# A change to a kernel

A Trainium2 kernel in raw Bass. Each change is traced through the code before it is run; then its result is given, and at the end why.

## The inputs

From the reference program:

~~~python
D_MODEL = 1024
BATCH = 1
SEQ = 512
DEPTH = 2
HEAD_DIM = 64
N_HEADS = D_MODEL // HEAD_DIM
ATTN_DIM = N_HEADS * HEAD_DIM
D_FF = 256 * ((8 * D_MODEL // 3 + 255) // 256)
ROPE_THETA = 10000.0
RMS_EPS = 1e-6
N_A_LAYERS = DEPTH // 2
N_B_LAYERS = DEPTH - N_A_LAYERS
MOBA_BLOCK = 256
MOBA_TOPK = 3
MOBA_Q_CHUNK = 16
DILATED_BRANCHES = ((128, 1), (512, 4), (2048, 16))
N_BRANCHES = len(DILATED_BRANCHES)
N_SUBLAYERS = 3
kernel_name = "yoco_moba_longnet_macaron_adaln"
_drawn_inputs = setup_inputs
def setup_inputs(seed: int = 0) -> dict:
    key = jax.random.key(seed)
    ks = jax.random.split(key, 17)
    D, F = D_MODEL, D_FF
    def w(k, shape, fan_in, gain=1.0):
        return jax.random.normal(k, shape, jnp.float32) * (gain * fan_in ** -0.5)
    def norm_gain(k, shape):
        return 1.0 + 0.05 * jax.random.normal(k, shape, jnp.float32)
    return {
        "x": jax.random.normal(ks[0], (BATCH, SEQ, D), jnp.float32),
        "c": jax.random.normal(ks[1], (BATCH, D), jnp.float32),
        "ada_w": w(ks[2], (DEPTH, D, N_SUBLAYERS * 3 * D), D, 0.5),
        "ada_b": 0.02 * jax.random.normal(ks[3], (DEPTH, N_SUBLAYERS * 3 * D), jnp.float32),
        "norm_g": norm_gain(ks[4], (DEPTH, N_SUBLAYERS, D)),
        "ffn_w_gate": w(ks[5], (DEPTH, 2, D, F), D),
        "ffn_w_up": w(ks[6], (DEPTH, 2, D, F), D),
        "ffn_w_down": w(ks[7], (DEPTH, 2, F, D), F),
        "moba_w_qkv": w(ks[8], (N_A_LAYERS, D, 3 * ATTN_DIM), D),
        "moba_w_o": w(ks[9], (N_A_LAYERS, ATTN_DIM, D), ATTN_DIM),
        "kv_ada_w": w(ks[10], (D, 2 * D), D, 0.5),
        "kv_ada_b": 0.02 * jax.random.normal(ks[11], (2 * D,), jnp.float32),
        "kv_norm_g": norm_gain(ks[12], (D,)),
        "kv_w": w(ks[13], (D, N_BRANCHES * 2 * ATTN_DIM), D),
        "dil_w_q": w(ks[14], (N_B_LAYERS, D, N_BRANCHES * ATTN_DIM), D),
        "dil_w_o": w(ks[15], (N_B_LAYERS, ATTN_DIM, D), ATTN_DIM),
        "final_g": norm_gain(ks[16], (D,)),
    }
def setup_inputs(seed=0):
    import zlib
    import numpy as np
    out = dict(_drawn_inputs(seed))
    spreads = {}
    factors = {'ada_b': 2.789, 'norm_g': 3.48, 'kv_ada_b': 8.0, 'kv_norm_g': 8.0}
    for name, (base, spread) in spreads.items():
        noise = np.random.default_rng([zlib.crc32(name.encode()), seed]).standard_normal(out[name].shape)
        drawn = base * np.exp(spread * noise) if base else spread * noise
        out[name] = __import__('jax').numpy.asarray(drawn.astype(out[name].dtype))
    for name, factor in factors.items():
        out[name] = (out[name] * factor).astype(out[name].dtype)
    return out
~~~

## The kernel

This version passes the check below. Parts that the changes do not touch are left out, as marked.

~~~python
from contextlib import ExitStack
import numpy as np
import concourse.bass as bass
from concourse import mybir
F32 = mybir.dt.float32
F32R = mybir.dt.float32r
BF16 = mybir.dt.bfloat16
ALU = mybir.AluOpType
ACT = mybir.ActivationFunctionType
P = 128
D = 1024
S = 512
F = 2816
HEADS = 16
HD = 64
# ... lines 16 to 18 left out
TT = S // P
G = HEADS // 4
HALF = HD // 2
NB = 3
UNIT = 1024
PAIR = 256
# ... lines 25 to 45 left out
FIRST_COLS = 2 * P
# ... lines 47 to 60 left out
STEPS, EARLY, PRE = 16, 4, 6
# ... lines 62 to 67 left out
READ_OUT = {"mixA": {1: ((0, 0),), 2: ((0, 1),), 7: ((1, 0),), 8: ((1, 1),), 15: ((2, 0), (2, 1))},
# ... lines 69 to 72 left out
OUT_K = 6
OUT_N = OUT_K * P
# ... lines 75 to 85 left out
TAIL_BANK = {"woA": (0, 1, 2, 3, 4, 6, 5, 0), "woB": (0, 1, 2, 4, 5, 6, 7, 0)}
# ... lines 87 to 89 left out
def build(nc, x_t, c_col, ada_first, ada, ada_bias, gains, gate_up, down, mixa_w, kv_w, mixb_w, cos_t, sin_t,
          mask_a, mask_b, ident_in, out):
    with ExitStack() as ctx:
        def sem(name):
            return ctx.enter_context(nc.semaphore(name))
        def sb(stack, name, shape, dt=F32):
            return stack.enter_context(nc.sbuf_tensor(name, shape, dt))
# ... lines 97 to 104 left out
        ident = sb(ctx, "ident", [P, P])
# ... lines 106 to 133 left out
        with ExitStack() as mixer_space:
            cos = sb(mixer_space, "cos", [P, S])
            sin = sb(mixer_space, "sin", [P, S])
            rotated = sb(mixer_space, "rotated", [P, 2, S])
            rot_st = sb(mixer_space, "rot_st", [P, 2, 2, S], F32R)
            v_out = sb(mixer_space, "v_out", [P, 4, TT, 2, HD], F32R)
            q_st = sb(mixer_space, "q_st", [P, 2, NB, S], F32R)
            k_hi = sb(mixer_space, "k_hi", [P, 2, NB, S], F32R)
# ... lines 142 to 149 stand in the diff
            m_b = sb(mixer_space, "m_b", [P, TT, 6 * P], BF16)
            negmax = sb(mixer_space, "negmax", [P, 2])
            denom = sb(mixer_space, "denom", [P, 4])
            rdenom = sb(mixer_space, "rdenom", [P, 2])
        ps = ctx.enter_context(nc.psum_tensor("ps", [P, 8, 512], F32))
        flat = ps[:].rearrange("p b n -> p (b n)")
        rb = ps[:, 4, :]
        stat = ps[:, 5, 0:TT]
        first_ps = [ps[:, (6, 7, 5)[k % 3], 0:2] for k in range(KT)]
        ada_ps = flat[:, 6 * 512:6 * 512 + ADA_W]
# ... lines 160 to 165 stand in the diff
            return nc.dram_tensor(name, shape, F32, kind="Internal").ap()
        dram_q = {"A": scratch("qa", (G, 1, 2, 2, P, S)), "B": scratch("qb", (G, NB, 2, 2, P, S))}
        dram_k = {"A": scratch("ka", (G, 1, 2, 2, P, S)), "B": scratch("kb", (G, NB, 2, 2, P, S))}
        dram_v = {"A": scratch("va", (G, 1, 4, P, TT * 2 * HD)), "B": scratch("vb", (G, NB, 4, P, TT * 2 * HD))}
        w_landed = [sem("w_landed0"), sem("w_landed1")]
        w_hi_done = sem("w_hi_done")
# ... lines 172 to 197 left out
        q_direct = sem("q_direct")
        q_landed, k_landed, v_landed = sem("q_landed"), sem("k_landed"), sem("v_landed")
        rot_hi_done, rot_lo_done = sem("rot_hi_done"), sem("rot_lo_done")
        v_hi_done = sem("v_hi_done")
        rb_kept_done = sem("rb_kept_done")
        s_done, negmax_done, exp_done = sem("s_done"), sem("negmax_done"), sem("exp_done")
# ... lines 204 to 209 stand in the diff
        h_read = sem("h_read")
        y_done, out_stored = sem("y_done"), sem("out_stored")
        carrier = sem("carrier")
        def classes(ap):
            return ap.rearrange("p (c l) -> p c l", c=4)
        def by_class(ap):
            return ap.rearrange("p (l c) -> p c l", c=4)
        def h_count(name):
            order = ("ffn0", "mixA", "woA", "ffn1", "kv", "ffn2", "mixB", "woB", "ffn3")
# ... lines 219 to 221 left out
        def groups(eng, is_a, group):
# ... lines 223 to 226 left out
        def w_dma(sp, u, slot, src, first=False):
# ... lines 228 to 231 left out
        def w_split_hi(act, u, slot, n=UNIT, first=False):
# ... lines 233 to 235 left out
            nc.scalar.copy(w_hi[:, slot, 0:n], w_raw[:, slot, 0:n]).then_inc(w_hi_done, 1)
# ... lines 237 to 244 left out
        def pe_k_tile(bank, slot, k4, in_hi, in_lo, k, last_k):
            for j in range(2):
                cols = slice(k4 * PAIR + j * P, k4 * PAIR + (j + 1) * P)
                mm = three_passes(ps[:, bank + j, :], w_hi[:, slot, cols], w_lo[:, slot, cols],
                                  in_hi[:, k, :], in_lo[:, k, :], k == 0, k == last_k)
            return mm
        def pe_k_tile_v(bank, slot, k4, k, last_k, in_hi=h_hi, in_lo=h_lo):
            cols = slice(k4 * PAIR, (k4 + 1) * PAIR)
            for t in range(TT):
                o = ps[:, bank + t // 2, (t % 2) * PAIR:(t % 2 + 1) * PAIR]
                tokens = slice(t * P, (t + 1) * P)
                mm = three_passes(o, in_hi[:, k, tokens], in_lo[:, k, tokens],
# ... lines 257 to 264 left out
        def pe_first_stats(pe):
            pe.wait_ge(sq_taken, KT - 1)
            for t in range(TT):
                mm = nc.tensor.matmul(stat[:, t:t + 1], tmp[:, 2, t * P:(t + 1) * P], ones[:, 0:1],
                                      start=True, stop=True)
            mm.then_inc(stat_done, 1)
        def pe_first_col(pe, k):
            if k in FIRST_ON_PE:
                pe.wait_ge(first_landed[2 * k + 1], 16)
                for half in range(2):
                    for r in range(FIRST_ROWS):
                        cols = slice(r * FIRST_COLS + half * P, r * FIRST_COLS + (half + 1) * P)
# ... lines 277 to 280 left out
            for v in range(2 * k, 2 * k + (1 if k in FIRST_ON_PE else 2)):
                for half in range(2):
                    mm = nc.tensor.matmul(first_ps[k][:, half:half + 1],
                                          ada0[:, v, half * P:(half + 1) * P], ones[:, 0:1],
                                          start=k not in FIRST_ON_PE and v % 2 == 0 and half == 0, stop=True, skip_group_check=True)
            mm.then_inc(col_summed, 1)
            if k == KT - 1:
                pe.sem_inc(ada_summed, 2)
        def pe_first_pairs(pe):
            for k in range(KT):
# ... lines 291 to 296 left out
                for pair in range(2):
                    for half in range(2):
                        c = (2 * pair + k % 2) * PAIR + half * P
                        mm = three_passes(ps[:, 2 * pair + half, :], w_hi[:, j % 2, c:c + P],
                                          w_lo[:, j % 2, c:c + P], h_hi[:, k, :], h_lo[:, k, :],
                                          k == 0, k == KT - 1)
                    if k == KT - 1 and pair == 0:
                        mm.then_inc(first_pair, 1)
                if k % 2 == 1:
                    mm.then_inc(unit_used, 1)
                if k + 2 < KT:
                    pe_first_col(pe, k + 2)
        def pe_stats(pe, r, name=None):
# ... lines 310 to 315 left out
            for t in range(TT):
                mm = nc.tensor.matmul(stat[:, t:t + 1], tmp[:, 2, t * P:(t + 1) * P], ones[:, 0:1],
                                      start=True, stop=True)
            mm.then_inc(stat_done, 1)
# ... lines 320 to 326 left out
        def pe_ada_sum(pe, block):
            pe.wait_ge(ada_added, adds_before(block) + KT)
            pe.wait_ge(mod_ready, block)
            for n in range(KT):
                cols = slice(n * P, (n + 1) * P)
                mm = nc.tensor.transpose(ada_ps[:, cols], ada_acc[:, cols], ident[:])
            mm.then_inc(ada_summed, 1)
        def pe_pair(pe, u0, pair, bank, ks, in_hi, in_lo, k_ready=None, between=None):
            last_k, k = sum(ks) - 1, 0
            for j, kn in enumerate(ks):
# ... lines 337 to 339 left out
                for k4 in range(kn):
                    if k_ready is not None:
                        k_ready(pe, k)
                    mm = pe_k_tile(bank, j % 2, k4, in_hi, in_lo, k, last_k)
                    k += 1
                mm.then_inc(unit_used, 1)
# ... lines 346 to 389 left out
        def pe_out_part(pe, name, part):
            tile, ks = part
            if ks[0] == 0:
                out_unit_ready(pe, name, tile)
                if tile < 3:
                    pe.wait_ge(pair_free, PAIR0[name] + (1 if tile < (2 if name == "woA" else 1) else 2))
                else:
                    pe.wait_ge(part_added, (0 if name == "woA" else KT) + tile - 2)
            for k in ks:
                if tile == 0 and k < OUT_BY_POOL:
                    pe.wait_ge(out_in_low, (0 if name == "woA" else OUT_BY_POOL) + k + 1)
                elif tile == 0:
                    pe.wait_ge(h_lo_done, h_count(name) + k + 1)
                cols = slice(k * P, (k + 1) * P)
                mm = three_passes(ps[:, tile % 3, :], w_hi[:, tile % 2, cols], w_lo[:, tile % 2, cols],
                                  h_hi[:, k, :], h_lo[:, k, :], k == 0, k == OUT_K - 1)
            if ks[-1] == OUT_K - 1:
                mm.then_inc(unit_used, 1)
        def pe_out_tail(pe, name, tile, k):
            slot, c = tile // 4, (tile % 4 * 2 + k - OUT_K) * P
            if k == OUT_K:
                if tile % 4 == 0:
                    out_unit_ready(pe, name, 8 + slot)
                if tile == 0:
                    pe.wait_ge(h_lo_done, h_count(name) + OUT_K + 1)
                scored = G * STEPS * (1 if name == "woA" else 2)
                if tile < 3:
# ... lines 417 to 424 stand in the diff
                    pe.wait_ge(o_done, scored)
            elif tile == 0:
                pe.wait_ge(h_lo_done, h_count(name) + KT)
            mm = three_passes(ps[:, TAIL_BANK[name][tile], :], w_hi[:, slot, c:c + P], w_lo[:, slot, c:c + P],
                              h_hi[:, k, :], h_lo[:, k, :], k == OUT_K, k == KT - 1)
            if k == KT - 1:
                mm.then_inc(unit_used if tile % 4 == 3 else tile_done, 1)
        def pe_kv(pe):
# ... lines 433 to 436 left out
            with pe.Fori(0, G * NB // 2) as i:
                pe_pair(pe, i * 8 + u0, i * 4 + p0 - 2, 0, FULL_KS, kv_h_hi, kv_h_lo, h_ready)
                pe_pair(pe, i * 8 + u0 + 2, i * 4 + p0 - 1, 2, FULL_KS, kv_h_hi, kv_h_lo)
                for j in range(4):
# ... lines 441 to 444 left out
                    for k in (2 * j, 2 * j + 1):
                        cols = slice(k % 2 * 2 * PAIR, (k % 2 + 1) * 2 * PAIR)
                        for t in range(TT):
                            tokens = slice(t * P, (t + 1) * P)
                            mm = three_passes(ps[:, V_BANK + t, :], kv_h_hi[:, k, tokens], kv_h_lo[:, k, tokens],
                                              w_hi[:, j % 2, cols], w_lo[:, j % 2, cols], k == 0, k == KT - 1)
                    mm.then_inc(unit_used, 1)
        def pe_mixer(pe, name):
            layer = name[-1]
            is_a = layer == "A"
            nb = 1 if is_a else NB
            u0, p0, h0 = UNIT0[name], PAIR0[name], h_count(name)
            st0, hd0 = (0, 0) if is_a else (STEPS * G, HEADS)
            def tiles(s):
                return s % 4 + 1 if is_a else 6
            def substep(g, n):
# ... lines 461 to 464 left out
                if is_a:
# ... lines 466 to 470 left out
                    if pair == 2:
                        mm = pe_k_tile_v(bank, unit % 2, k % 4, k, KT - 1)
                    else:
                        mm = pe_k_tile(bank, unit % 2, k % 4, h_hi, h_lo, k, KT - 1)
                else:
                    if n % 4 == 0:
                        pe.wait_ge(pair_free, g * 3 + p0 + pair + (1 if unit in (0, 2, 4) else 2))
                    for j in range(2):
                        kt = 2 * (n % 4) + j
                        cols = slice(kt * P, (kt + 1) * P)
                        if n < 4:
                            pe.wait_ge(h_lo_done, h0 + kt + 1)
                        mm = three_passes(ps[:, unit % 3, :], w_hi[:, unit % 2, cols],
                                          w_lo[:, unit % 2, cols], h_hi[:, kt, :], h_lo[:, kt, :],
                                          kt == 0, kt == KT - 1)
                if n % 4 == 3:
                    mm.then_inc(unit_used, 1)
                elif n > 20 - 1 and not is_a and isinstance(g, int) and g == G - 1:
                    mm.then_inc(h_read, 1)
            def score(a, s):
                sl, i = (s // 4) % 2, s % 4
                if i == 0:
                    pe.wait_ge(k_landed, a * 512 + 128 * (hd0 + s // 4) + 128)
                    pe.wait_ge(q_landed, a * 256 + 64 * (hd0 + s // 4) + 64)
                    if s == 0 and not is_a:
                        pe.wait_ge(q_direct, a * 64 + 64)
                if s >= 1:
                    pe.wait_ge(negmax_done, a * STEPS + st0 + s)
                tile, past = slice(i * P, (i + 1) * P), slice(0, (i + 1) * P)
                if is_a:
                    qs = [q_st[:, sl, 0, tile]]
                    keys = [(k_hi[:, sl, 0, past], k_lo[:, sl, 0, past], scores[:, past])]
                else:
                    keys = [(k_hi[:, sl, 0, :], k_lo[:, sl, 0, :], scores[:, 0:4 * P])]
                    for b in (1, 2):
                        keys.append((k_hi[:, sl, b, tile], k_lo[:, sl, b, tile],
                                     scores[:, (3 + b) * P:(4 + b) * P]))
                    qs = [q_st[:, sl, b, tile] for b in range(NB)]
                for q, (kh, kl, o) in zip(qs, keys):
                    nc.tensor.matmul(o, q, kh, start=True, stop=False)
                    mm = nc.tensor.matmul(o, q, kl, start=False, stop=True)
                mm.then_inc(s_done, 1)
            def transpose_p(a, s):
                st = a * STEPS + st0 + s
                pe.wait_ge(exp_done, st + 1)
                if s >= 1:
                    pe.wait_ge(pt_lo_done, st)
                for n in range(tiles(s)):
                    mm = nc.tensor.transpose(pt_ps[:, n * P:(n + 1) * P], probs[:, s % 2, n * P:(n + 1) * P],
# ... lines 520 to 531 stand in the diff
                for n in range(tiles(s)):
# ... lines 533 to 543 stand in the diff
                                             o_rows[:, t, hp * P:(hp + 1) * P], ident[:])
                mm.then_inc(ot_done, 1)
            def group(g, a, following):
                if a is None:
                    for n in range(24):
                        substep(g, n)
# ... lines 550 to 552 left out
                wo = "wo" + layer
                def early(n):
                    if following is not None:
                        substep(following, n)
                    else:
                        pe_out_part(pe, wo, OUT_AHEAD[n])
# ... lines 559 to 564 left out
                for s in range(STEPS):
                    subs = steps.get(s, ()) if gemm else ()
                    score(a, s)
                    if s == (12 if is_a else 11):
                        transpose_o(a, 0)
                    if s == 15:
# ... lines 571 to 576 stand in the diff
                        substep(g, n)
# ... lines 578 to 591 stand in the diff
            wo, a = "wo" + layer, G - 1
            for s in range(STEPS):
                subs = OUT_SUBSTEPS.get(s, ())
                score(a, s)
                if s == (12 if is_a else 11):
                    transpose_o(a, 0)
                for part in subs[:1]:
# ... lines 599 to 604 stand in the diff
                    pe_out_part(pe, wo, part)
                if s == 15:
                    pe_out_tail(pe, wo, 2, OUT_K)
# ... lines 608 to 620 stand in the diff
            for k in (OUT_K, KT - 1):
                pe_out_tail(pe, wo, KT - 1, k)
        def ada_dma(sp, block, k, first=False):
            slot = k % ADA_SLOTS
            if not first:
                sp.wait_ge(ada_added, adds_before(block) + k - ADA_SLOTS + 1)
            sp.dma_start(ada_raw[:, slot, :], ada[block, k]).then_inc(ada_landed[slot], 16)
        def ada_add(dve, block, k):
# ... lines 629 to 636 left out
            else:
                dve.wait_ge(ada_added, adds_before(block) + k)
                nc.vector.scalar_tensor_tensor(out=ada_acc[:], in0=ada_raw[:, slot, :],
                                               scalar=c_act[:, k:k + 1], in1=ada_acc[:],
                                               op0=ALU.mult, op1=ALU.add).then_inc(ada_added, 1)
# ... lines 642 to 649 left out
        def first_add(dve, chunk, rows):
# ... lines 651 to 654 left out
            for r in rows:
                for v in FIRST_CHUNKS[chunk]:
# ... lines 657 to 659 left out
                    else:
                        dve.wait_ge(ada_added, n - 1)
                        nc.vector.scalar_tensor_tensor(out=acc, in0=ada0[:, v, r * FIRST_COLS:(r + 1) * FIRST_COLS],
                                                       scalar=c_act[:, row:row + 1], in1=acc,
                                                       op0=ALU.mult, op1=ALU.add).then_inc(ada_added, 1)
                    n += 1
        def first_mod(dve, k):
            dve.wait_ge(col_summed, k + 1)
            nc.vector.tensor_tensor(mod[:, 0, k:k + 1], first_ps[k][:, 0:1], mod_bias[:, 0, k:k + 1],
                                    ALU.add).then_inc(col_stored, 1)
# ... lines 670 to 673 left out
        def mod_store(dve, block):
            dve.wait_ge(ada_summed, block + 1)
            nc.vector.tensor_reduce(mod_sum[:], ada_ps.rearrange("p (n l) -> p n l", n=KT),
                                    mybir.AxisListType.X, ALU.add).then_inc(lanes_summed, 1)
            dve.wait_ge(lanes_summed, block - 1)
            at = slice(block, block + 1) if isinstance(block, int) else bass.ds(block, 1)
            nc.vector.tensor_tensor(mod[:, at, :], mod_sum[:].rearrange("p (o n) -> p o n", o=1),
                                    mod_bias[:, at, :], ALU.add).then_inc(mod_ready, 1)
# ... lines 682 to 720 left out
        def dve_first(dve):
# ... lines 722 to 728 left out
            def low(k):
                dve.wait_ge(h_hi_done, k + 1)
                nc.vector.scalar_tensor_tensor(out=h_lo[:, k, :], in0=tmp[:, 3 + k % 2, :],
                                               scalar=mod[:, 0, k:k + 1], in1=h_hi[:, k, :].bitcast(F32),
                                               op0=ALU.add, op1=ALU.subtract).then_inc(h_lo_done, 1)
            for n in range(1, KT):
# ... lines 735 to 737 left out
                nc.vector.tensor_tensor(tmp[:, 2, :], tmp[:, 0 if n == 1 else 2, :], tmp[:, SQ_SLOT[n % 4], :],
                                        ALU.add).then_inc(sq_taken, 1)
            w_split_lo(dve, 0, 0)
            dve.wait_ge(consts_in, 16 * 3)
            nc.vector.tensor_scalar(mod_sum[:], mod_bias[:, 1, :], 1.0, None, ALU.add).then_inc(col_stored, 1)
# ... lines 743 to 775 left out
        def act_first(act):
# ... lines 777 to 793 left out
            nc.scalar.activation(silu_g[:, 0, :], ps[:, 0, :], ACT.Silu).then_inc(silu_done, 1)
            act.wait_ge(unit_used, 4)
            nc.scalar.activation(silu_g[:, 1, :], ps[:, 2, :], ACT.Silu).then_inc(silu_done, 1)
            w_split_hi(act, 5, 1)
            for b in range(2):
                act.wait_ge(pair_free, b + 3)
                nc.scalar.copy(act_hi[:, b:b + 1, :], prod[:, b:b + 1, :]).then_inc(act_hi_done, 1)
# ... lines 801 to 809 left out
        def next_rows(dve, block, rows):
            h0 = h_count("ffn2")
            def low(k):
                dve.wait_ge(h_hi_done, h0 + k + 1)
                nc.vector.scalar_tensor_tensor(out=h_lo[:, k, :], in0=next_tmp[:, k % 2, :],
                                               scalar=mod[:, block, k:k + 1], in1=h_hi[:, k, :].bitcast(F32),
                                               op0=ALU.add, op1=ALU.subtract).then_inc(h_lo_done, 1)
# ... lines 817 to 867 left out
        def dve_residual(dve, name, u0, p0, ks, r, res, block, factor, col_n, ada_block=None):
# ... lines 869 to 873 left out
            def body(i, last):
                for b in range(2):
# ... lines 876 to 883 left out
                    for j in range(2):
                        n = i * 4 + 2 * b + j
                        nc.vector.scalar_tensor_tensor(
                            out=x[:, bass.ds(n, 1), :], in0=ps[:, 2 * b + j:2 * b + j + 1, :],
                            scalar=g_col[:, bass.ds(n, 1)], in1=x[:, bass.ds(n, 1), :], op0=ALU.mult,
                            op1=ALU.add).then_inc(x_first if j == 0 else pair_free, 1)
                    for j in range(2):
# ... lines 891 to 893 left out
                        nc.vector.tensor_tensor(tmp[:, 2, :], tmp[:, 2, :], tmp[:, j, :],
                                                ALU.add).then_inc(sum_done, 1)
# ... lines 896 to 898 left out
        def act_ffn(act, f, r_next):
            name = f"ffn{f}"
            u0, p0 = UNIT0[name], PAIR0[name]
            def body(i, last=False):
                for b in range(2):
# ... lines 904 to 906 left out
                    nc.scalar.activation(silu_g[:, b, :], ps[:, 2 * b, :], ACT.Silu).then_inc(silu_done, 1)
# ... lines 908 to 911 left out
                    nc.scalar.copy(act_hi[:, t, :], prod[:, b:b + 1, :]).then_inc(act_hi_done, 1)
# ... lines 913 to 1026 left out
        def rope_multiply(dve, x1, x2, rope_n, halves=(0, 1)):
# ... lines 1028 to 1036 left out
        def rope_add(pool, pair, n):
# ... lines 1038 to 1041 left out
            nc.gpsimd.tensor_tensor(rotated[:, 1, :], tmp[:, 2, :], tmp[:, 3, :],
                                    ALU.add).then_inc(rope_done, 1)
        def rot_high(act, n, busy, busy_n):
            act.wait_ge(rope_done, n * 2 + 2)
            act.wait_ge(busy, busy_n)
            nc.scalar.copy(rot_st[:, 0], rotated[:]).then_inc(rot_hi_done, 1)
# ... lines 1048 to 1059 left out
        def v_high(act, bank, n, used):
            act.wait_ge(unit_used, used)
            act.wait_ge(v_stored, n * 16)
            for half in range(2):
                nc.scalar.copy(v_part(half, 0), v_ps(bank, half)).then_inc(v_hi_done, 1)
        def v_low(dve, bank, n, halves=(0, 1)):
# ... lines 1066 to 1076 left out
        v_both = (v_out[:], q_st[:].rearrange("p l b s -> p (l b s)")[:, 0:4 * TT * 2 * HD]
# ... lines 1078 to 1083 left out
        def act_kv(act, block):
            u0, n0 = UNIT0["kv"], rope_before("kv") // 2
            def body(i):
# ... lines 1087 to 1093 left out
                for half in range(2):
                    for q in range(2):
                        nc.scalar.copy(v_both_part(q, half, 0), v_both_ps(q, half)).then_inc(v_hi_done, 1)
            act.wait_ge(xar_done, KT * NORMS.index("ffn2"))
            nc.scalar.copy(rb_kept[:], rb).then_inc(rb_kept_done, 1)
# ... lines 1099 to 1130 left out
        def pool_kv(pool):
            p0 = PAIR0["kv"]
            with pool.Fori(0, G * NB // 2) as i:
# ... lines 1134 to 1138 left out
                for q in range(2):
                    pool.wait_ge(pair_free, i * 4 + p0 + 2 + q + 3)
                    pool.sem_inc(carrier, 1)
                    pool.dma_start(dram_v["B"].rearrange("g b j p n -> (g b) j p n")
                                   .rearrange("(n q) j p e -> n q j p e", q=2)[i, q].rearrange("j p n -> p j n"),
                                   v_both[q].rearrange("p j t a d -> p j (t a d)").bitcast(F32)).then_inc(v_stored, 16)
# ... lines 1145 to 1168 left out
        def load_rows(sp, tile, dram, a, j, copy, part, landed, n_b=None):
# ... lines 1170 to 1175 left out
        def head_free(sp, layer, a, j, done):
# ... lines 1177 to 1181 left out
            sp.wait_ge(done, (a * 4 + (0 if layer == "A" else HEADS) + j - 1) * 4 + 1)
        def load_k(sp, layer, a, j):
            if j == 0:
                sp.wait_ge(k_stored, (a + 1) * 16 if layer == "A" else 16 * 16)
# ... lines 1186 to 1189 left out
        def load_v(sp, layer, a, j):
            if j == 0:
                sp.wait_ge(v_stored, (a + 1) * 16 if layer == "A" else 16 * 16)
# ... lines 1193 to 1216 left out
        def mixer_bases(name):
            is_a = name[-1] == "A"
# ... lines 1219 to 1274 left out
        def act_mixer(act, name):
            is_a, nb, hd0, st0 = mixer_bases(name)
            u0 = UNIT0[name]
            rope0 = rope_before(name) // 2
            def rot(g, pair):
                if is_a:
# ... lines 1281 to 1286 left out
            def exp(a, s):
                w = (s % 4 + 1 if is_a else 6) * P
                act.wait_ge(negmax_done, a * STEPS + st0 + s + 1)
                nc.scalar.activation(probs[:, s % 2, 0:w], probs[:, s % 2, 0:w], ACT.Exp,
                                     bias=negmax[:, s % 2:s % 2 + 1], scale=-1.0,
                                     accum_out=denom[:, s % 4:s % 4 + 1]).then_inc(exp_done, 1)
# ... lines 1293 to 1299 stand in the diff
                n = slice(n, n + 1) if isinstance(n, int) else bass.ds(n, 1)
                nc.scalar.copy(att[:, n, :], ps[:, bank:bank + 1, :]).then_inc(att_done, 1)
            def group(g, a, gemm, attend, early):
                def split(j):
                    if gemm:
                        out = isinstance(g, int) and g * 6 + j >= 6 * G
                        w_split_hi(act, g * 6 + u0 + j, j % 2, OUT_N if out else UNIT)
                if not attend:
# ... lines 1308 to 1314 left out
                    if is_a:
# ... lines 1316 to 1320 left out
                for s in range(STEPS):
                    if s == (12 if is_a else 11):
# ... lines 1323 to 1330 left out
                    if gemm and is_a and s == 14:
# ... lines 1332 to 1344 left out
            wo, a = "wo" + name[-1], G - 1
# ... lines 1346 to 1359 left out
        def act_out_in(act, name, k):
# ... lines 1361 to 1364 left out
            if k >= OUT_K - 2:
                act.wait_ge(att_done, (0 if name == "woA" else KT) + k + 2)
            nc.scalar.copy(classes(h_hi[:, k, :]), out_view(name)(att[:, k, :])).then_inc(h_hi_done, 1)
        def act_out_high(act, name, n):
            w_split_hi(act, UNIT0[name] + n, n % 2, OUT_N if n < 8 else UNIT)
        def act_out_last(act, name):
            act.wait_ge(ot_done, KT if name == "woA" else 2 * KT)
            nc.scalar.copy(classes(h_hi[:, KT - 1, :]),
                           out_view(name)(ps[:, OT_BANK[name[-1]], :])).then_inc(h_hi_done, 1)
            act.wait_ge(h_hi_done, h_count(name) + KT)
            act.sem_inc(att_done, 1)
        def act_out_tail(act, name, r):
            u0 = UNIT0[name]
            act.wait_ge(stat_done, r)
            act.wait_ge(rope_done, 16 if name == "woA" else 64)
# ... lines 1380 to 1400 left out
        def dve_out_add(dve, name, n):
            dve.wait_ge(unit_used, UNIT0[name] + n + 1)
            nc.vector.scalar_tensor_tensor(out=x[:, n, :], in0=ps[:, n % 3, :], scalar=g_col[:, n:n + 1],
                                           in1=x[:, n, :], op0=ALU.mult, op1=ALU.add).then_inc(part_added, 1)
        def dve_out_tail(dve, name, r):
            u0 = UNIT0[name]
            dve_out_in(dve, name, KT - 1, ps[:, OT_BANK[name[-1]], :])
            def add_square(n):
                dve.wait_ge(sq_done, n + 8 * r + 1)
                dve.wait_ge(sum_done, n - 1 + 9 * (r - 1))
                nc.vector.tensor_tensor(tmp[:, 2, :], tmp[:, 2, :], tmp[:, n % 2, :],
                                        ALU.add).then_inc(sum_done, 3 if n == KT - 1 else 1)
            for n in range(KT):
                if n % 4 == 3:
                    dve.wait_ge(unit_used, u0 + 9 + n // 4)
                else:
                    dve.wait_ge(tile_done, (0 if name == "woA" else 6) + n - n // 4 + 1)
                if n == 0:
                    dve.wait_ge(part_added, KT if name == "woA" else 2 * KT)
                nc.vector.scalar_tensor_tensor(out=x[:, n, :], in0=ps[:, TAIL_BANK[name][n], :],
                                               scalar=g_col[:, n:n + 1], in1=x[:, n, :], op0=ALU.mult,
                                               op1=ALU.add).then_inc(x_first, 1)
# ... lines 1423 to 1427 left out
        def dve_mixer(dve, name, g_block, col_n):
            is_a, nb, hd0, st0 = mixer_bases(name)
            u0, rope0 = UNIT0[name], rope_before(name)
            dve.wait_ge(tables_in, TABLES[name])
            def negated_max(a, s):
                i = s % 4
                w = (i + 1 if is_a else 6) * P
                mask = m_a[:, (3 - i) * P:TT * P] if is_a else m_b[:, i, :]
                dve.wait_ge(s_done, a * STEPS + st0 + s + 1)
                dve.sem_inc(carrier, 1)
                nc.vector.tensor_tensor_reduce(
                    out=probs[:, s % 2, 0:w], in0=scores[:, 0:w], in1=mask, scale=-(HD ** -0.5),
                    scalar=FAR, op0=ALU.add, op1=ALU.min,
                    accum_out=negmax[:, s % 2:s % 2 + 1]).then_inc(negmax_done, 1)
            def o_scale(a, s):
                st = a * STEPS + st0 + s
# ... lines 1444 to 1462 stand in the diff
                if is_a and pair == 2:
                    v_low(dve, mixa_bank(g, pair), g, (half,))
                elif is_a:
                    bank = mixa_bank(g, pair)
                    rope_multiply(dve, bank, bank + 1, g * 4 + rope0 + 2 * pair, (half,))
                else:
                    rope_multiply(dve, 2 * pair % 3, (2 * pair + 1) % 3, g * 6 + rope0 + 2 * pair, (half,))
            def rot_n(g, pair):
                return g * (2 if is_a else 3) + rope0 // 2 + pair
            def group(g, a, gemm, attend, early):
# ... lines 1473 to 1476 left out
                if not attend:
                    for pair in range(3):
# ... lines 1479 to 1485 left out
                        if pair < 2 or not is_a:
# ... lines 1487 to 1493 left out
                for s in range(STEPS):
                    negated_max(a, s)
                    if s in SPLIT_LO:
                        split(SPLIT_LO[s])
                    halves = READ_OUT[name].get(s, ()) if gemm and not (first and s <= 2) else ()
                    for pair, half in halves[:1]:
                        read_out(g, pair, half)
                    if s >= 1:
# ... lines 1502 to 1514 stand in the diff
            groups(dve, is_a, lambda g: group(g, g - 1, True, True, True))
            group(G - 1, G - 2, True, True, False)
            wo, a = "wo" + name[-1], G - 1
            dve.wait_ge(mod_ready, g_block + 1)
            nc.vector.tensor_scalar(g_col[:], mod[:, g_block, :], 1.0, None, ALU.mult).then_inc(col_ready, 1)
            dve.wait_ge(col_ready, col_n)
            dve_out_in(dve, wo, OUT_BY_POOL)
            for s in range(STEPS):
                negated_max(a, s)
                if s in OUT_LOW:
                    dve_out_low(dve, wo, OUT_LOW[s])
                if s >= 1:
# ... lines 1527 to 1540 stand in the diff
            p0, rope0 = PAIR0[name], rope_before(name)
            def group(g, last=False):
                for pair in range(3):
                    p = g * 3 + p0 + pair
                    if is_a and pair == 2:
                        if last:
                            out_low()
                        v_store(pool, p, dram_v["A"][g, 0])
                        continue
                    n = g * (2 if is_a else 3) + rope0 // 2 + pair
# ... lines 1551 to 1553 left out
                    if not is_a:
                        if pair == 2:
                            pool.wait_ge(q_direct, g * 64 + 64)
                        rot_store(pool, n, dram_q["B"][g, pair], q_stored)
                    elif pair == 0:
                        rot_store(pool, n, dram_q["A"][g, 0], q_stored)
                    else:
                        rot_store(pool, n, dram_k["A"][g, 0], k_stored)
            def out_low():
                for k in range(OUT_BY_POOL):
                    pool_out_in(pool, "wo" + layer, k)
# ... lines 1565 to 1568 left out
            w_split_lo(pool, UNIT0["wo" + layer] + 9, 1)
        block = ctx.enter_context(nc.Block())
        @block.sync
        def _(sp):
# ... lines 1573 to 1579 left out
            sp.dma_start(ident[:], ident_in).then_inc(consts_in, 16)
# ... lines 1581 to 1718 left out
def pack_out(w):
    parts = [np.pad(pack_pair(w[:OUT_N, n * P:(n + 1) * P]), ((0, 0), (0, UNIT - OUT_N))) for n in range(KT)]
# ... lines 1721 to 1728 left out
def kernel(**inputs):
# ... lines 1730 to 1739 left out
    def halves(w):
# ... lines 1741 to 1761 left out
    first = ada[:, :2 * D].reshape(2, FIRST_ROWS, P, 2, KT, P).transpose(4, 0, 2, 1, 3, 5)
# ... lines 1763 to 1790 left out
~~~

## The check

Each version is built for the chip and then run in the instruction-level simulator with its race detector on. The run must end, and the outputs must be finite and agree with the reference within bounds. A version can fail by a data race, a semaphore race, a deadlock, NaN or inf, wrong values, a read of memory that it has not written, or a refusal by the build. The simulator fills memory that was never written with NaN and refuses most reads of bytes that still belong to an earlier tile.

## Change 1, to the kernel above

~~~diff
--- before.py
+++ after.py
@@ -142,8 +142,8 @@
             k_lo = sb(mixer_space, "k_lo", [P, 2, NB, S], F32R)
             v_st = sb(mixer_space, "v_st", [P, 2, NB, TT, 2, HD], F32R)
             probs = sb(mixer_space, "probs", [P, 2, 6 * P])
-            pt_hi = sb(mixer_space, "pt_hi", [P, 2, 6 * P], F32R)
-            pt_lo = sb(mixer_space, "pt_lo", [P, 2, 6 * P], F32R)
+            pt = sb(mixer_space, "pt", [P, 2, 2, 6 * P], F32R)
+            o_cols = sb(mixer_space, "o_cols", [P, 2, 2 * HD])
             o_rows = sb(mixer_space, "o_rows", [P, TT, 4 * HD])
             att = sb(mixer_space, "att", [P, KT, S])
             m_a = sb(mixer_space, "m_a", [P, TT * P], BF16)
@@ -160,6 +160,7 @@
         scores = flat[:, 4 * 512:4 * 512 + 6 * P]
         pt_ps = flat[:, 6 * 512:6 * 512 + 6 * P]
         O_BANK = {"A": 5, "B": 3}
+        turned_ps = ps[:, 7, 4 * HD:8 * HD]
         OT_BANK = {"A": 7, "B": 3}
         V_BANK = 4
         def scratch(name, shape):
@@ -204,6 +205,7 @@
         t_done, pt_hi_done, pt_lo_done = sem("t_done"), sem("pt_hi_done"), sem("pt_lo_done")
         pv_done, rd_done, o_done = sem("pv_done"), sem("rd_done"), sem("o_done")
         o_sum_done = sem("o_sum_done")
+        o_folded, o_turned = sem("o_folded"), sem("o_turned")
         ot_done = sem("ot_done")
         att_done = sem("att_done")
         out_in_low = sem("out_in_low")
@@ -417,8 +419,10 @@
                     pe.wait_ge(part_added, (0 if name == "woA" else KT) + (7, 8, 6)[tile])
                 elif tile == KT - 1:
                     pe.wait_ge(x_first, X_FIRST[name] + 1)
-                elif TAIL_BANK[name][tile] in (6, 7):
+                elif TAIL_BANK[name][tile] == 6 or name == "woA":
                     pe.wait_ge(pt_lo_done, scored)
+                elif TAIL_BANK[name][tile] == 7:
+                    pe.wait_ge(o_done, scored)
                 elif name == "woB" or tile == 4:
                     pe.wait_ge(negmax_done, scored)
                 elif tile == 6:
@@ -520,12 +524,14 @@
                                              ident[:])
                 mm.then_inc(t_done, 1)
             def weigh_v(a, s):
-                sl, o_ps = (s // 4) % 2, ps[:, O_BANK[layer], 0:2 * HD]
+                sl = (s // 4) % 2
                 pe.wait_ge(pt_lo_done, a * STEPS + st0 + s + 1)
                 if s % 4 == 0:
                     pe.wait_ge(v_landed, a * 64 + 16 * (hd0 + s // 4) + 16)
-                if s >= 1:
+                if s >= 1 and is_a:
                     pe.wait_ge(o_done, a * STEPS + st0 + s)
+                elif s >= 1:
+                    pe.wait_ge(o_folded, a * STEPS + s)
                 if not is_a and s in (0, 9):
                     pe.wait_ge(att_done, a * 2 + 2 * (st0 // STEPS) + (1 if s == 0 else 2))
                 n_last = tiles(s) - 1
@@ -533,11 +539,26 @@
                     b, t = (0, n) if n < 4 else (n - 3, s % 4)
                     cols = slice(n * P, (n + 1) * P)
                     v_both = v_st[:, sl, b, t].rearrange("p h d -> p (h d)")
-                    nc.tensor.matmul(o_ps, pt_hi[:, s % 2, cols], v_both, start=n == 0, stop=False)
-                    mm = nc.tensor.matmul(o_ps, pt_lo[:, s % 2, cols], v_both, start=False, stop=n == n_last)
+                    if is_a:
+                        o_ps = ps[:, O_BANK["A"], 0:2 * HD]
+                        nc.tensor.matmul(o_ps, pt[:, s % 2, 0, cols], v_both, start=n == 0, stop=False)
+                        mm = nc.tensor.matmul(o_ps, pt[:, s % 2, 1, cols], v_both, start=False, stop=n == n_last)
+                    else:
+                        mm = nc.tensor.matmul(ps[:, O_BANK["B"], 0:2 * P], v_both, pt[:, s % 2, :, cols],
+                                              start=n == 0, stop=n == n_last)
                 mm.then_inc(pv_done, 1)
+            def turn_o(a, s):
+                if is_a:
+                    return
+                pe.wait_ge(o_folded, a * STEPS + s + 1)
+                pe.wait_ge(pt_lo_done, a * STEPS + st0 + min(s + 2, STEPS))
+                if s >= 1:
+                    pe.wait_ge(o_done, a * STEPS + st0 + s)
+                nc.tensor.transpose(turned_ps[:, 0:2 * HD], o_cols[:, s % 2, :], ident[:]).then_inc(o_turned, 1)
             def transpose_o(a, hp):
-                pe.wait_ge(o_done, a * STEPS + st0 + (9 if hp == 0 else 16))
+                pe.wait_ge(o_done, a * STEPS + st0 + (16 if hp == 1 else 9 if is_a else 8))
+                if not is_a:
+                    pe.wait_ge(o_folded, a * STEPS + (9 if hp == 0 else 16))
                 pe.wait_ge(att_done, a * 2 + 2 * (st0 // STEPS) + hp + 1)
                 for t in range(TT):
                     mm = nc.tensor.transpose(ps[:, OT_BANK[layer], t * P:(t + 1) * P],
@@ -571,6 +592,8 @@
                         early(0)
                     for n in subs[:1]:
                         substep(g, n)
+                    if s >= 3:
+                        turn_o(a, s - 3)
                     if s >= 1:
                         transpose_p(a, s - 1)
                     for n in subs[1:]:
@@ -578,14 +601,17 @@
                     if s >= 2:
                         weigh_v(a, s - 2)
                 early(1)
+                turn_o(a, 13)
                 transpose_p(a, 15)
                 weigh_v(a, 14)
                 early(2)
                 weigh_v(a, 15)
+                turn_o(a, 14)
                 early(3)
-                transpose_o(a, 1)
+                turn_o(a, 15)
                 if following is None:
                     early(4)
+                transpose_o(a, 1)
             group(0, None, 1)
             groups(pe, is_a, lambda g: group(g, g - 1, g + 1))
             group(G - 1, G - 2, None)
@@ -599,6 +625,8 @@
                     pe_out_part(pe, wo, part)
                 if s == 15:
                     pe_out_tail(pe, wo, 0, OUT_K)
+                if s >= 3:
+                    turn_o(a, s - 3)
                 if s >= 1:
                     transpose_p(a, s - 1)
                 for part in subs[1:]:
@@ -608,13 +636,17 @@
                 if s >= 2:
                     weigh_v(a, s - 2)
             pe_out_tail(pe, wo, 3, OUT_K)
+            turn_o(a, 13)
             transpose_p(a, 15)
             weigh_v(a, 14)
             pe_out_tail(pe, wo, 1, OUT_K)
             weigh_v(a, 15)
-            pe_out_tail(pe, wo, 4, OUT_K)
+            turn_o(a, 14)
+            for tile in (4,) if is_a else (4, 5):
+                pe_out_tail(pe, wo, tile, OUT_K)
+            turn_o(a, 15)
             transpose_o(a, 1)
-            for tile in (5, 6):
+            for tile in (5, 6) if is_a else (6,):
                 pe_out_tail(pe, wo, tile, OUT_K)
             for tile in range(KT - 1):
                 pe_out_tail(pe, wo, tile, KT - 1)
@@ -1293,7 +1325,7 @@
             def round_pt(a, s):
                 w = (s % 4 + 1 if is_a else 6) * P
                 act.wait_ge(t_done, a * STEPS + st0 + s + 1)
-                nc.scalar.copy(pt_hi[:, s % 2, 0:w], pt_ps[:, 0:w]).then_inc(pt_hi_done, 1)
+                nc.scalar.copy(pt[:, s % 2, 0, 0:w], pt_ps[:, 0:w]).then_inc(pt_hi_done, 1)
             def att_copy(a, hp):
                 act.wait_ge(ot_done, a * 2 + 2 * (st0 // STEPS) + hp + 1)
                 bank, n = OT_BANK[name[-1]], a * 2 + hp
@@ -1444,19 +1476,42 @@
                 dve.wait_ge(exp_done, st + 1)
                 nc.vector.reciprocal(rdenom[:, s % 2:s % 2 + 1],
                                      denom[:, s % 4:s % 4 + 1]).then_inc(rd_done, 1)
-                dve.wait_ge(pv_done, st + 1)
-                parts = ps[:, O_BANK[name[-1]], 0:2 * HD].rearrange("p (h d) -> p d h", h=2)
-                o_sum = ps[:, O_BANK[name[-1]], (2 + s % 2) * HD:(3 + s % 2) * HD]
+                if is_a:
+                    dve.wait_ge(pv_done, st + 1)
+                    halves, o_sum = ps[:, O_BANK["A"], 0:2 * HD], ps[:, O_BANK["A"], (2 + s % 2) * HD:(3 + s % 2) * HD]
+                else:
+                    dve.wait_ge(o_turned, a * STEPS + s + 1)
+                    halves, o_sum = turned_ps[:, 0:2 * HD], turned_ps[:, (2 + s % 2) * HD:(3 + s % 2) * HD]
+                parts = halves.rearrange("p (h d) -> p d h", h=2)
                 nc.vector.tensor_reduce(o_sum, parts, mybir.AxisListType.X, ALU.add).then_inc(o_sum_done, 1)
                 dve.wait_ge(rd_done, st + 1)
                 dve.wait_ge(o_sum_done, st + 1)
                 j = s // 4
                 nc.vector.tensor_scalar(o_rows[:, s % 4, j * HD:(j + 1) * HD], o_sum,
                                         rdenom[:, s % 2:s % 2 + 1], None, ALU.mult).then_inc(o_done, 1)
+            def o_fold(a, s):
+                dve.wait_ge(pv_done, a * STEPS + st0 + s + 1)
+                nc.vector.tensor_tensor(o_cols[:, s % 2, :], ps[:, O_BANK["B"], 0:2 * HD],
+                                        ps[:, O_BANK["B"], 2 * HD:4 * HD], ALU.add).then_inc(o_folded, 1)
+            def o_finish(a, s):
+                if is_a and s >= 2:
+                    o_scale(a, s - 2)
+                if not is_a and s >= 3:
+                    o_scale(a, s - 3)
+                if not is_a and s >= 2:
+                    o_fold(a, s - 2)
+            def o_finish_last(a):
+                if not is_a:
+                    o_scale(a, 13)
+                    o_fold(a, 14)
+                o_scale(a, 14)
+                if not is_a:
+                    o_fold(a, 15)
+                o_scale(a, 15)
             def split_pt(a, s):
                 w = (s % 4 + 1 if is_a else 6) * P
                 dve.wait_ge(pt_hi_done, a * STEPS + st0 + s + 1)
-                nc.vector.tensor_tensor(pt_lo[:, s % 2, 0:w], pt_ps[:, 0:w], pt_hi[:, s % 2, 0:w].bitcast(F32),
+                nc.vector.tensor_tensor(pt[:, s % 2, 1, 0:w], pt_ps[:, 0:w], pt[:, s % 2, 0, 0:w].bitcast(F32),
                                         ALU.subtract).then_inc(pt_lo_done, 1)
             def read_out(g, pair, half):
                 dve.wait_ge(unit_used, g * 6 + u0 + 2 * pair + 2)
@@ -1502,13 +1557,11 @@
                         split_pt(a, s - 1)
                     for pair, half in halves[1:]:
                         read_out(g, pair, half)
-                    if s >= 2:
-                        o_scale(a, s - 2)
+                    o_finish(a, s)
                     if gemm and s in ROT_LO[name]:
                         rot_low(dve, rot_n(g, ROT_LO[name][s]))
                 split_pt(a, 15)
-                o_scale(a, 14)
-                o_scale(a, 15)
+                o_finish_last(a)
                 if early:
                     split(8)
             group(0, None, True, False, True)
@@ -1527,14 +1580,12 @@
                     split_pt(a, s - 1)
                 for k in OUT_IN.get(s, ()):
                     dve_out_in(dve, wo, k)
-                if s >= 2:
-                    o_scale(a, s - 2)
+                o_finish(a, s)
                 if s in OUT_ADD:
                     dve_out_add(dve, wo, OUT_ADD[s])
             dve_out_add(dve, wo, 7)
             split_pt(a, 15)
-            o_scale(a, 14)
-            o_scale(a, 15)
+            o_finish_last(a)
         def pool_mixer(pool, name):
             layer = name[-1]
             is_a, nb, hd0, st0 = mixer_bases(name)
~~~

### Trace

1. Hunks in order.
 - `pt_hi`, `pt_lo` become one `pt` [P,2,2,768] F32R. `o_cols` [P,2,128] F32 is added, 1 KiB per partition.
 - `turned_ps` names bank 7, columns 256:512.
 - New semaphores `o_folded` and `o_turned`.
 - `pe_out_tail`: the chain of waits for tiles 3 to 6 is rewritten.
 - `weigh_v`: layer B now makes v the stationary operand and `pt` hi/lo the moving one, into bank 3 columns 0:256. Its wait becomes `o_folded`.
 - New `turn_o`; new waits in `transpose_o`.
 - PE loops gain `turn_o` calls; layer B's tail tile 5 moves before `transpose_o(a, 1)`.
 - `round_pt` and `split_pt` are renamed to `pt`. `o_scale` reads `turned_ps` in layer B. New `o_fold`, `o_finish` and `o_finish_last`, called in the DVE loops.

2. Names and space. `pt` takes 2·2·768·4 = 12,288 bytes, the same as the two old tensors together. Growth is 1,024 bytes from `o_cols`, which is small. Writers: `round_pt` writes `pt[:, s % 2, 0]`, `split_pt` writes `pt[:, s % 2, 1]`, and `weigh_v` waits `pt_lo_done` for step s, which follows `pt_hi_done`. Every printed use is renamed. Closed.

3. Layer B arithmetic. The stationary operand is v_both [128 tokens, 128 (h d)]; the moving one is [128, 2, 128], so 256 columns, under the 512 limit. The output has rows (h d) and columns hi queries then lo queries. `o_fold` adds the two column halves, `turn_o` transposes to [queries, (h d)], and `o_scale` reduces over h through `"p (h d) -> p d h"`. The algebra is that of the old form.

4. Operands of `o_fold`: in0 is `ps[:, O_BANK["B"], 0:2 * HD]` and in1 is `ps[:, O_BANK["B"], 2 * HD:4 * HD]`, both PSUM. The Trainium skill's PSUM page says that a VectorE instruction may take at most one tensor input from PSUM, and that a second one is read as zeros with no error. On the chip, the lo product would then be lost. Whether the build refuses the instruction or the simulator models the zeros is not shown. This is a real fault whose outcome here is open.

5. Layer B loop, bank 7. Does `turn_o` at step s collide with readers of `pt_ps` (768 columns from bank 6, so bank 7 columns 0:256)? At s = 3, `turn_o(a, 0)` waits `pt_lo_done` for min(0+2,16) = 2 splits, so `split_pt(1)` and `round_pt(1)` are over. `transpose_p(2)` follows on PE. DVE at step 3 runs `split_pt(2)`, which waits for ACT's `pt_hi_done`, hence for `transpose_p(2)`; only then does `o_scale(0)` touch bank 7. At s = 4, `turn_o(a, 1)` waits `o_done` for one scale, so DVE has left the bank before PE writes again. Closed by `pe.wait_ge(o_done, a * STEPS + st0 + s)`.

6. Layer B loop, progress. At s = 4, `weigh_v(2)` needs `o_folded` ≥ 16a+2, which is folds 0 and 1, issued by DVE at steps 2 and 3. `turn_o(1)` needs fold 1, from DVE step 3. DVE's `o_scale(1)` at step 4 needs `turn_o(1)`, issued by PE before `transpose_p(3)`. Last trips: PE runs turn 13, transpose_p 15, weigh 14, weigh 15 (needs fold 14), turn 14, turn 15. DVE runs split 15, scale 13, fold 14, scale 14, fold 15, scale 15. `weigh_v(15)` waits fold 14, which follows scale 13, whose turn came earlier; scale 14 waits for turn 14, which PE reaches after `weigh_v(15)`. No cycle.

7. `transpose_o(a, 0)` in layer B runs at s = 11, before that step's `turn_o(8)`. It waits `o_done` for 8 scales and `o_folded` for 9. DVE step 10 runs `o_scale(7)` and `o_fold(8)`, giving exactly 8 and 9. Fold 8 done also means that bank 3 has been read before `transpose_o` writes it. `weigh_v(9)` comes later in that step, behind its `att_done` wait. Closed.

8. `pe_out_tail` for woB: tiles 0 to 6 use banks 0,1,2,4,5,6,7. Tile 5 on bank 6 waits `pt_lo_done` ≥ 128, after `transpose_p(15)` has been issued. Tile 6 on bank 7 waits `o_done` ≥ 128, after `turn_o(15)`. Tiles 3 and 4 keep `negmax_done`. Closed for woB.

9. `pe_out_tail` for woA: `TAIL_BANK["woA"]` is (0, 1, 2, 3, 4, 6, 5, 0), so tile 3 is bank 3. Before the change tile 3 failed every printed test: not bank 6 or 7, not woB, not tile 4, not tile 6. So it carried none of these waits. Now `elif TAIL_BANK[name][tile] == 6 or name == "woA":` captures every woA tile from 3 to 6, and tile 3 executes `pe.wait_ge(pt_lo_done, scored)` with scored = 4·16·1 = 64.

10. Can the count be 64 at that point? The call is `pe_out_tail(pe, wo, 3, OUT_K)`, directly after the last `for s in range(STEPS)` loop and before `transpose_p(a, 15)`. With a = 3, the loop has issued `transpose_p` up to step 14. `pt_lo_done` is printed with one increment, in `split_pt`, once per step: 48 from groups 0 to 2 and 15 from steps 0 to 14, so 63. The 64th is `split_pt(15)`, which waits `pt_hi_done` ≥ 64. That comes from `round_pt(3, 15)`, which waits `t_done` ≥ 64. That increment belongs to `transpose_p(3, 15)`, standing behind the blocked wait in PE's own stream.

11. Could something else open it? `k == OUT_K` holds for this call, so the wait branch is taken. The early branches cover only tile < 3 and tile 7. Layer B's splits come after layer A. Nothing printed supplies another increment. PE waits on DVE, DVE on ACT, ACT on PE: a closed cycle on every schedule.

12. Another effect: woA tile 6 on bank 5 loses its `o_done` wait and takes `pt_lo_done`, though `o_scale` in layer A still reads and writes bank 5. `transpose_o(a, 1)` waits `o_done` for 16 scales and precedes tile 6 on PE, so that order holds anyway.

13. Ranking: the woA tile 3 wait is certain and met at the end of layer A, before layer B ever runs `o_fold`. The two PSUM inputs could come first only if the builder refuses them, which nothing printed shows. Otherwise that fault lies behind the hang. The forecast is a deadlock in the first output projection, with PE at `pt_lo_done` 63 of 64.

Verdict before the run: it deadlocks (chance of passing: 3 in 100).

### Result

The version was refused by the build.

~~~text
AssertionError: tensor_tensor: in0 and in1 cannot both be in PSUM; an instruction reads at most one non-scalar input from PSUM (copy one to SBUF first)
  line 1568, in <lambda>: groups(dve, is_a, lambda g: group(g, g - 1, True, True, True))
  line 1560, in group: o_finish(a, s)
  line 1502, in o_finish: o_fold(a, s - 2)
  line 1494, in o_fold: nc.vector.tensor_tensor(o_cols[:, s % 2, :], ps[:, O_BANK["B"], 0:2 * HD],
~~~

## Trying a fix

Step 4 found it: the refused in0 and in1 in `o_fold` are columns 0:128 and 128:256 of PSUM bank 3. One `tensor_reduce` input must cover both halves. Steps 9 and 10 found the hidden hang: woA tile 3 must not wait for `pt_lo_done` 64, so `name == "woA"` goes.

~~~diff
--- before.py
+++ after.py
@@ -420,5 +420,5 @@
                 elif tile == KT - 1:
                     pe.wait_ge(x_first, X_FIRST[name] + 1)
-                elif TAIL_BANK[name][tile] == 6 or name == "woA":
+                elif TAIL_BANK[name][tile] == 6:
                     pe.wait_ge(pt_lo_done, scored)
                 elif TAIL_BANK[name][tile] == 7:
@@ -1492,6 +1492,7 @@
             def o_fold(a, s):
                 dve.wait_ge(pv_done, a * STEPS + st0 + s + 1)
-                nc.vector.tensor_tensor(o_cols[:, s % 2, :], ps[:, O_BANK["B"], 0:2 * HD],
-                                        ps[:, O_BANK["B"], 2 * HD:4 * HD], ALU.add).then_inc(o_folded, 1)
+                passes = ps[:, O_BANK["B"], 0:4 * HD].rearrange("p (h q) -> p q h", h=2)
+                nc.vector.tensor_reduce(o_cols[:, s % 2, :], passes, mybir.AxisListType.X,
+                                        ALU.add).then_inc(o_folded, 1)
             def o_finish(a, s):
                 if is_a and s >= 2:
~~~

The reduce has one PSUM input and adds column q to column 128 + q, the form that `o_scale` already uses. For woA, tile 3 waits for nothing here again, tile 4 for `negmax_done`, tile 5 for `pt_lo_done` and tile 6 for `o_done`. No count or space changes. What remains open is the 3-D moving operand of `weigh_v`, and `early(4)` now ahead of `transpose_o(a, 1)`, whose parts are left out. A pass is likelier than not. Chance of passing: 80 in 100.

The patched version passed the check.

The run shows that the build accepts the reduce, that both passes are summed within bounds, and that the first output projection ends; no run on a chip was made. It also settles the two open points of the forecast, the 3-D moving operand and `early(4)`. The patch cures the fault and gives up no part of the change but the `name == "woA"` condition. "must cover both halves" is too strong: the message also allows "copy one to SBUF first". No run tested the wait hunk alone.

## Why change 1 failed

The deciding rule is that a VectorE instruction takes at most one tensor input from PSUM; the builder enforces it, and the Trainium skill's PSUM page states it. Before the change `weigh_v` accumulated both passes into the same columns on TensorE, so no VectorE add of two PSUM views was needed.

The second fault breaks another rule: a wait in PE's stream may not need a count that depends on a later instruction of that same stream. Before the change tile 3 of woA fell through the whole chain of waits.

On a chip. The build refuses this version, so no program exists and nothing reaches a chip.

The trace in hindsight. Step 4 quoted the two operands and the skill's rule, then left the outcome open. Step 13 went wrong: it ranked the deadlock first because layer A's end precedes layer B's `o_fold` in a run. The build writes every engine's program, `o_fold` included, before any run starts, so order of execution could not put a wait ahead of an illegal operand. Step 13 named a refusal as the one exception, but set it aside because "nothing printed shows" it. The check names "a refusal by the build" as a failure, and both slices are static.

The deadlock of steps 9 to 11 recounts correctly, but no run met it: the refusal came first, and the patched version no longer has the wait. There, woA's tile 6 on bank 5 also falls through again to the branch `elif tile == 6:`, so the loss noted in step 12 is gone too.

To carry over. When a change adds a VectorE instruction that reads PSUM, count its tensor inputs there; two break a rule that the build can enforce, and such a refusal comes before any deadlock that only a run would meet.
